# A change to a kernel

A Trainium2 kernel in raw Bass. Each change is traced through the code before it is run; then its result is given, and at the end why.

## The inputs

From the reference program:

~~~python
D_MODEL = 1024
BATCH = 1
SEQ = 1024
DEPTH = 1
CHUNK = 64
Q_BLOCK = 128
NORM_EPS = 1e-6
GDN_HEADS = 4
GDN_HEAD_DIM = 128
GDN_WIDTH = GDN_HEADS * GDN_HEAD_DIM
CONV_WIDTH = 4
MLA_HEADS = 8
MLA_NOPE_DIM = 64
MLA_ROPE_DIM = 32
MLA_V_DIM = 64
MLA_Q_RANK = 256
MLA_KV_RANK = 128
MLA_WIDTH = MLA_HEADS * MLA_V_DIM
ROPE_THETA = 10000.0
MIX_WIDTH = GDN_WIDTH + MLA_WIDTH
D_FF = 4 * D_MODEL
IN_SIZES = (GDN_WIDTH, GDN_WIDTH, GDN_WIDTH, GDN_WIDTH, GDN_HEADS, GDN_HEADS,
            MLA_Q_RANK, MLA_KV_RANK, MLA_ROPE_DIM)
IN_WIDTH = 4 * GDN_WIDTH + 2 * GDN_HEADS + MLA_Q_RANK + MLA_KV_RANK + MLA_ROPE_DIM
CONV_WIDTH_2 = 512
CONV_GROUPS = 8
CONV_TAPS = 3
N_HEADS = 8
HEAD_DIM = 64
ATTN_WIDTH = N_HEADS * HEAD_DIM
D_FF_2 = 4 * D_MODEL
N_MOD = 6
EPS = 1e-6
IN_COLS = 3 * CONV_WIDTH_2 + 3 * ATTN_WIDTH + 2 * D_MODEL
_drawn_inputs = setup_inputs
def setup_inputs(seed=0):
    out = dict(first_inputs(seed))
    for name, value in second_inputs(seed + 1).items():
        if name != "x":
            out[name + "_2"] = value
    return out
def setup_inputs(seed=0):
    import zlib
    import numpy as np
    out = dict(_drawn_inputs(seed))
    spreads = {}
    factors = {'q_norm': 3.555,
     'b_ada_2': 5.437,
     'g_post_mix_2': 4.236,
     'g_pre_mlp_2': 4.196,
     'g_post_mlp_2': 4.137}
    for name, (base, spread) in spreads.items():
        noise = np.random.default_rng([zlib.crc32(name.encode()), seed]).standard_normal(out[name].shape)
        drawn = base * np.exp(spread * noise) if base else spread * noise
        out[name] = __import__('jax').numpy.asarray(drawn.astype(out[name].dtype))
    for name, factor in factors.items():
        out[name] = (out[name] * factor).astype(out[name].dtype)
    return out
~~~

## The kernel

This version passes the check below. Parts that the changes do not touch are left out, as marked.

~~~python
import math
from contextlib import ExitStack
import concourse.bass as bass
import numpy as np
from concourse import mybir
F32 = mybir.dt.float32
F32R = mybir.dt.float32r
I32 = mybir.dt.int32
ALU = mybir.AluOpType
ACT = mybir.ActivationFunctionType
AX_X = mybir.AxisListType.X
P = 128
# ... lines 13 to 16 left out
HALF = 512
# ... lines 18 to 28 left out
Q_RANK = 256
KV_RANK = 128
ROPE_THETA = 10000.0
GATE_COL = 3 * GDN_W
TAIL_COL = 4 * GDN_W
TAIL_W = 2 * GDN_HEADS + Q_RANK + KV_RANK + ROPE
LAT_CQ = 2 * GDN_HEADS
LAT_CKV = LAT_CQ + Q_RANK
LAT_KR = LAT_CKV + KV_RANK
GDN_PANELS = 3 * GDN_HEADS
CONV2 = 512
CONV2_TAPS = 3
CONV2_PANELS = CONV2 // P
CONV2_ORDER = (1, 2, 0)
SB_HEADS = 8
SB_DIM = 64
IN2_Q = 3 * CONV2
IN2_K = IN2_Q + 512
IN2_V = IN2_K + 512
IN2_GA = IN2_V + 512
IN2_GB = IN2_GA + D
N_MOD = 6
FFN_STEPS = D_FF // 256
FFN_CHUNKS = FFN_STEPS // 4
ADA_TILES = N_MOD * KD
UP_FIRST = (1, 5, 6, 2, 7)
UP_LAST = (5, 6, 2, 7, 3, 4)
UP_EARLY = (1, 5, 6, 2, 7, 4, 3)
def up_order():
    order = [(0, p) for p in UP_FIRST]
    for u in range(1, FFN_STEPS):
        order += [(u, 1), (u - 1, 4), (u - 1, 3)]
        order += [(u, p) for p in (UP_FIRST[1:] if u < FFN_STEPS - 1 else UP_LAST)]
    return order
UP_ORDER = up_order()
UP_AT = {x: n for n, x in enumerate(UP_ORDER)}
UP_PREP = [(0, p) for p in UP_EARLY] + [(1, 1)] + UP_ORDER[8:]
UP_READY = {x: n + 1 for n, x in enumerate(UP_PREP)}
UP_SLOTS = 8
UP_TOTAL = len(UP_ORDER)
UP_BANK = {1: 0, 6: 0, 7: 0, 4: 0, 2: 1, 5: 2, 3: 2}
COPY_AT = {x: n + 1 for n, x in enumerate(x for x in UP_ORDER if x[1] in (1, 6, 7, 4))}
OUT_AFTER = {2: 2, 7: 5, 3: 3}
def up_outs(n):
    if n < 0:
        return ()
    u, p = UP_ORDER[n]
    if u == FFN_STEPS - 1 and p == 3:
        return ((u, 5), (u, 3))
    return ((u, OUT_AFTER[p]),) if p in OUT_AFTER and (u, p) != (FFN_STEPS - 1, 7) else ()
def up_adds(n):
    u, p = UP_ORDER[n] if n < len(UP_ORDER) else (0, 0)
    return ((u, {5: 1, 6: 2, 7: 3, 3: 4}[p]),) if p in (5, 6, 7, 3) and n >= UP_SLOTS else ()
OUT_ORDER = [x for n in range(len(UP_ORDER)) for x in up_outs(n)]
OUT_AT = {x: n + 1 for n, x in enumerate(OUT_ORDER)}
SUM_ORDER = [(0, 1), (0, 2), (0, 3), (0, 4)] + [x for n in range(len(UP_ORDER)) for x in up_adds(n)]
SUM_AT = {x: n + 1 for n, x in enumerate(SUM_ORDER)}
ADA_SHARE = [3, 4] * 6 + [3, 3]
DOWN_ORDER = (1, 2, 5, 6, 3, 7, 4)
DOWN_GROUP = {1: 0, 2: 0, 6: 0, 5: 1, 3: 1, 7: 1, 4: 1}
DOWN_TOTAL = 7 * FFN_CHUNKS
LATER = {
    "up_prod": ("mla_scores", 64), "down_done": ("mla_turned", 96), "early_prod": ("mla_pv", 32), "up_hi_done": ("mla_exp_done", 66),
    "down_hi": ("mla_pt_done", 96), "up_copied": ("conv_tanh_done", 12), "early_copied": ("decay_done", 8), "t_hi_done": ("o_inter_done", 16),
    "up_squared": ("o_ss_done", 9), "early_squared": ("lat_done", 8), "up_lo_done": ("s_dec_done", 15), "up_sum_done": ("level_done", 40),
    "down_t_lo": ("o_rstd_done", 8), "down_t_sum": ("p_decay_done", 8), "up_out": ("v_new_done", 16), "up_hid": ("gdn_turn_read", 24),
# ... lines 95 to 101 stand in the diff
    first = sum(ADA_SHARE[:s])
    return range(first, first + (ADA_SHARE[s] if s < len(ADA_SHARE) else 0))
def ada_part_tiles(u, p):
    if u >= 2 and p in (1, 5):
        return ada_tiles(u - 2)[:2] if p == 1 else ada_tiles(u - 2)[2:]
    return ()
def ada_step_tile(u, p):
    n = {1: 0, 5: 1, 2: 2, 7: 3}.get(p)
    return ada_tiles(u - 1)[n:n + 1] if 1 <= u <= len(ADA_SHARE) and n is not None else ()
def down_before(i):
    group = DOWN_GROUP[DOWN_ORDER[i % 7]]
    return next((n for n in range(i - 1, -1, -1) if DOWN_GROUP[DOWN_ORDER[n % 7]] == group), None)
SB_PAIRS = SB_HEADS // 2
SB_ITEMS = 2 * NT
SB_SLOTS = 4
SB_LAG_TURN, SB_LAG_PV = 2, 4
SB_MASKED = -1e30
SB_ORDERS = ((3, 4, 2, 5, 1, 6, 0, 7),) * 3 + ((3, 4, 2, 7, 1, 6, 0, 5),)
SB_ROUND = 4
SB_PIECES = 3 * NT // 2
SB_SHARE = ((0, 1), (2, 3), (4, 5), (6, 7), (0, 1), (2, 3), (4, 5), (6, 7),
            (0, 1), (2, 3), (4, 5), (6, 7), (0, 1, 2), (3, 4, 5), (6, 7), ())
def sb_groups(s):
    first = sum(u // 2 // 4 + 1 for u in range(s))
    return range(first, first + s // 2 // 4 + 1)
SB_GROUPS = sb_groups(SB_ITEMS - 1)[-1] + 1
def sb_tile(i, s):
    return SB_ORDERS[i][s // 2]
def sb_width(i, s, f):
    return min(HALF, (sb_tile(i, s) + 1) * P - f * HALF)
def sb_pieces(s):
    return 1 + s // 2 % 2
def sb_turns(s):
    first = 6 * (s // SB_ROUND) + (0, 1, 2, 4)[s % SB_ROUND]
    return range(first, first + sb_pieces(s))
def sb_turn_position(g):
    i, rest = divmod(g, SB_GROUPS)
    return NT * i + next(s // 2 for s in range(SB_ITEMS) if rest in sb_turns(s))
def sb_piece(u, f):
    return 3 * (u // 2) + u % 2 + f
def sb_read(i, u, h, f):
    return 2 * SB_PIECES * i + 6 * (u // 2) + 2 * (u % 2) + (1 + u % 2) * h + f + 1
def sb_column(i, t):
    u = SB_ORDERS[i].index(t)
    return sorted(SB_ORDERS[i][u // 4 * 4:u // 4 * 4 + 4]).index(t) * P
def sb_runs(i, half):
    tiles = sorted(SB_ORDERS[i][4 * half:4 * half + 4])
    cuts = [n for n in range(4) if n == 0 or tiles[n] != tiles[n - 1] + 1] + [4]
    return [(tiles[a] * P, a * P, (b - a) * P) for a, b in zip(cuts, cuts[1:])]
def sb_group_tile(g):
    i, rest = divmod(g, SB_GROUPS)
    return NT * i + next(s // 2 for s in range(SB_ITEMS) if rest in sb_groups(s))
GDN_PAIRS = NT // 2
GDN_BLOCKS = 2 * GDN_HEADS // 2
GDN_FIRST_BANKS = (4, 0)
def gdn_blocks():
    return [(h, c, g) for h in range(2) for c in range(2) for g in range(2)]
def gdn_half(g):
    return slice(g * CHUNK, (g + 1) * CHUNK)
MLA_PAIRS = MLA_HEADS // 2
MLA_CHUNKS = 6
MLA_STEPS = (0, 1, 3, 4, 5, 7)
MLA_BANKS = (1, 3, 1, 3, 7, 7)
MLA_FIRST_BANKS = (7, 0, 1, 2, 3, 6)
MLA_FIRST_FEATS = (2, 4, 4, 4, 5, 6)
LAT_GROUPS = ((0, 0), (1, 0), (0, 1), (1, 1), (2, 0), (2, 1), (3, 0), (3, 1))
# ... lines 168 to 226 left out
    def __init__(self, sem, total, raws, his, los, after=None):
# ... lines 228 to 269 left out
    def link(self, ins):
        ins.then_inc(self.s, 1)
        self.n += 1
        self.eng.wait_ge(self.s, self.base + self.n)
# ... lines 274 to 279 left out
def two_blocks(nc, d, out):
    ctx = ExitStack()
    with ctx:
        sems = {}
        def sem(name):
            first = LATER[name][0] if name in LATER else name
            if first not in sems:
                sems[first] = ctx.enter_context(nc.semaphore(first))
            return sems[first]
# ... lines 289 to 406 left out
        x_acc = sb("x_acc", 193, [P, 4, HALF])
# ... lines 408 to 445 left out
        FFN_NORMS = [(tag, t) for part in (EARLY, LATE) for tag in ("ffn_post", "n3") for t in part]
        NORM_ORDER = [("n1", t) for t in range(NT)]
        for halves in (("mix_post", "n2"), None, ("mix_post2", "n4")):
            NORM_ORDER += [(tag, t) for part in (EARLY, LATE) for tag in halves for t in part] if halves else FFN_NORMS
# ... lines 450 to 519 left out
        def _(sp):
# ... lines 521 to 546 left out
            sp.dma_start(a_log_b[:], d["a_log"][0].partition_broadcast(P)).then_inc(sem("gdn_vec_in"), 16)
            sp.dma_start(dt_b[:], d["dt_bias"][0].partition_broadcast(P)).then_inc(sem("gdn_vec_in"), 16)
            sp.dma_start(out_norm_row[:], d["gdn_out_norm"][0].partition_broadcast(P)).then_inc(sem("gdn_vec_in"), 16)
# ... lines 550 to 559 left out
            for i in range(MLA_PAIRS):
                if i == 1:
                    R2.panel_done(sp, 0, GDN_PANELS - 1)
                    sp.dma_start(w_kv[:], d["w_kv_up"][0]).then_inc(sem("w_kv_in"), 16)
# ... lines 564 to 584 left out
                    sp.dma_start(mix_post_row[:], d["mix_post_norm"][0].partition_broadcast(P)).then_inc(sem("post_gain_in"), 16)
            def ffn_loads(run, ring, up, down):
                n0, i0 = UP_TOTAL * run, DOWN_TOTAL * run
                def spill(tiles):
                    for t in tiles:
                        sp.wait_ge(sem("resid_done"), 2 * NT * run + t + 1)
                        sp.dma_start(mid_d[run][t], resid[:, t, :]).then_inc(sem("mid_stored"), 16)
                def up_load(u):
                    sp.dma_start(up_raw[u % 2][:], up[:, :, 2 * u * P:2 * (u + 1) * P]).then_inc(sem(f"up_raw_in{u % 2}"), 16)
                spill(EARLY)
                sp.wait_ge(ring.split_done, ring.SLOTS + ring.base + (16 if run else 14))
                up_load(0)
                spill(LATE)
                sp.wait_ge(sem("t_lo_done"), FROM["t_lo_done"] + 14 * run + 7)
                up_load(1)
                def ada_load(n):
                    if n < ADA_TILES:
                        if n > 1:
                            sp.wait_ge(sem("ada_sum"), n - 1)
                        sp.dma_start(ada[n % 2][:], w_ada[:, :, n * P:(n + 1) * P]).then_inc(sem(f"ada_in{n % 2}"), 16)
                if run == 0:
                    sp.wait_ge(ring.split_done, ring.SLOTS + ring.base + 16)
                    ada_load(0)
                    ada_load(1)
                for u in range(FFN_STEPS):
                    tiles = ada_tiles(u - 1) if run == 0 and u else ()
                    for m in tiles[:1]:
                        ada_load(m + 2)
                    if u + 2 < FFN_STEPS:
                        sp.wait_ge(sem("up_lo_done"), FROM["up_lo_done"] + n0 + UP_READY[u, 4])
                        up_load(u + 2)
                    for m in tiles[1:]:
                        ada_load(m + 2)
                hid = hid_d[run].rearrange("(s j) p c -> p s j c", j=2)
                w = down.rearrange("(s j) p n -> p s j n", j=2)
                def a_load(c, n):
                    j, q = n % 10 - 1, n // 10 - 1
                    sp.dma_start(down_a[n], hid[:, 4 * c:4 * c + 4, j, q * HALF:(q + 1) * HALF]).then_inc(sem(f"down_a_in{n}"), 16)
                def b_load(c, n):
                    j, q = n // 10 - 1, n % 10 - 1
                    sp.dma_start(down_b[n], w[:, 4 * c:4 * c + 4, j, q * HALF:(q + 1) * HALF]).then_inc(sem(f"down_b_in{n}"), 16)
                def chunk_stored(c):
                    hid_stored(sp, run, 4 * c + 2)
                    hid_stored(sp, run, 4 * c + 3)
                def split(i):
                    sp.wait_ge(sem("down_t_lo"), FROM["down_t_lo"] + i0 + i + 1)
                last = FFN_STEPS - 1
                sp.wait_ge(sem("up_lo_done"), FROM["up_lo_done"] + n0 + UP_READY[last - 1, 4])
                b_load(0, 11)
                sp.wait_ge(sem("hid_early_stored"), FROM["hid_early_stored"] + 32 * (run + 1))
                chunk_stored(0)
                sp.wait_ge(sem("up_prod"), FROM["up_prod"] + n0 + UP_AT[last - 1, 3] + 1)
                a_load(0, 11)
                sp.wait_ge(sem("up_prod"), FROM["up_prod"] + n0 + UP_AT[last, 6] + 1)
                a_load(0, 12)
                sp.wait_ge(sem("up_prod"), FROM["up_prod"] + n0 + UP_AT[last, 7] + 1)
                b_load(0, 21)
                a_load(0, 21)
                b_load(0, 12)
                a_load(0, 22)
                b_load(0, 22)
                for c in range(1, FFN_CHUNKS):
                    i = 7 * (c - 1)
                    split(i + 2)
                    b_load(c, 11)
                    chunk_stored(c)
# ... lines 651 to 656 stand in the diff
                    b_load(c, 12)
                    split(i + 6)
                    b_load(c, 21)
                    a_load(c, 22)
                for i, tiles in ((4, (6, 7)), (5, (0, 1, 4, 5)), (6, (2, 3))):
                    split(DOWN_TOTAL - 7 + i)
                    for t in tiles:
                        sp.dma_start(resid[:, t, :], mid_d[run][t]).then_inc(sem(f"x_in{t}"), 16)
            ffn_loads(0, R3, w_up, w_down)
            sp.wait_ge(sem("down_t_lo"), FROM["down_t_lo"] + DOWN_TOTAL - 4)
            def w2_panel(col, j):
                return w_in2[:, :, bass.ds(col + j * P, P)]
            def conv_loads(i, slabs=range(3)):
                for j in slabs:
                    R5.load(sp, 3 * i, j, panel_view, w2_panel(CONV2_ORDER[j] * CONV2, i))
            conv_loads(0, range(2))
            sp.wait_ge(sem("ada_used"), N_MOD * KD + 2)
            conv_loads(0, range(2, 3))
            with sp.Fori(0, CONV2_PANELS - 1) as i:
                conv_loads(i + 1)
            def merge_loads(ring, gate_col, proj, i, slabs=range(4)):
                for j in slabs:
                    if j < 2:
                        ring.load(sp, 4 * i, j, panel_view, w2_panel(gate_col, 2 * i + j))
                    else:
                        ring.load(sp, 4 * i, j, lambda raw: raw[:, 0:HALF].rearrange("p (k n) -> p k n", n=P),
                                  proj[:, :, bass.ds((2 * i + j - 2) * P, P)])
            sp.wait_ge(sem("resid_done"), 2 * NT)
            merge_loads(R6, IN2_GA, w_pc, 0)
            with sp.Fori(0, KD // 2 - 1) as i:
                merge_loads(R6, IN2_GA, w_pc, i + 1)
            for j in range(4):
                R7.load(sp, 0, j, half_view(HALF), w_in2[:, 2 * j:2 * j + 2, IN2_V:IN2_V + HALF])
            with sp.Fori(0, SB_HEADS // 2) as i:
                R8.load(sp, 2 * i, 0, panel_view, w2_panel(IN2_Q, i))
                R8.load(sp, 2 * i, 1, panel_view, w2_panel(IN2_K, i))
            merge_loads(R9, IN2_GB, w_pa, 0, range(2))
            sp.wait_ge(sem("sb_o_done"), SB_HEADS + 2)
            merge_loads(R9, IN2_GB, w_pa, 0, range(2, 4))
            with sp.Fori(0, KD // 2 - 1) as i:
                merge_loads(R9, IN2_GB, w_pa, i + 1)
            for m in range(16):
                projection_load(R10, w_out2, m)
            ffn_loads(1, R10, w_up2, w_down2)
            out_tiles = out[0].rearrange("(t p) d -> t p d", p=P)
            for t in range(NT):
                sp.wait_ge(sem("resid_done"), 3 * NT + t + 1)
                sp.dma_start(out_tiles[t], resid[:, t, :]).then_inc(sem("out_stored"), 16)
            sp.wait_ge(sem("out_stored"), NT * 16)
        @block.gpsimd
        def _(pool):
            R1.credit(pool)
            pool.sem_inc(sem("conv_done"), 1)
            pool.sem_inc(sem("conv_in_done"), 2)
            pool.sem_inc(sem("ss_gdn_done"), 2)
            for name, credit in (("proj_read", 1), ("mla_o_done", 1),
                                 ("mla_exp_done", 2)):
                pool.sem_inc(sem(name), credit)
            for name, credit in (("kk_prod", 1), ("o_taken", 1), ("o_ss_done", 1), ("ada_used", 2), ("ada_read", 1), ("c2_cg_read", 1), ("c2_v_done", 1), ("c2_y_done", 1),
                                 ("m_gate_read", 2), ("m_done", 2), ("sb_o_done", 2)):
                pool.sem_inc(sem(name), credit)
            pch = Chain(pool, sem("pool_chain"))
            pch.link(pool.memset(half_neg[:], -0.5))
            def norm_rstd(tag, tiles):
                for t in tiles:
                    n, col = NORM_AT[tag, t], slice(t, t + 1)
                    pool.wait_ge(sem("norm_sq_done"), n + 1)
                    pool.tensor_scalar(mean_sq[:, col], ssq[:, col], 1.0 / D, EPS, ALU.mult, ALU.add)\
                        .then_inc(sem("norm_mean_done"), 1)
                    pool.wait_ge(sem("norm_mean_done"), n + 1)
                    pool.tensor_tensor(rstd[:, col], mean_sq[:, col], half_neg[:, 0:1], ALU.pow)\
                        .then_inc(sem("norm_rstd_done"), 1)
            norm_rstd("n1", EARLY)
            for m in range(8):
                R1.split(pool, 0, m // R1.nraw, m, 2 * T_COLS[m // 4][1])
# ... lines 732 to 769 left out
                pool.tensor_tensor(o_rstd[:], o_ms[:], half_neg[:, 0:GDN_HEADS], ALU.pow).then_inc(sem("o_rstd_done"), 1)
# ... lines 771 to 783 left out
                                .then_inc(sem("p_decay_done"), 1)
# ... lines 785 to 815 left out
            for tag, t in FFN_NORMS:
                norm_rstd(tag, [t])
                if (tag, t) in (("n3", 3), ("ffn_post", NT - 1)):
                    if tag == "n3":
                        pool.wait_ge(sem("down_t_lo"), FROM["down_t_lo"] + DOWN_TOTAL)
                    R5.split(pool, 0, 0, 0 if tag == "n3" else 1)
            pool.wait_ge(sem("down_done"), FROM["down_done"] + 4 * DOWN_TOTAL)
# ... lines 823 to 846 left out
        def _(pe):
# ... lines 848 to 1044 left out
            pe.wait_ge(sem("w_kv_in"), 16)
# ... lines 1046 to 1094 left out
            def gdn_state_products(i, k):
                a, c = k // 2, k % 2
                pe.wait_ge(sem("state_done"), 4 * i + k + 1)
                pe.wait_ge(sem("wu_done"), 4 * i + 2 * a + 2)
# ... lines 1099 to 1147 left out
            def gdn_pair(i):
                more = i < GDN_PAIRS - 1
                if i:
                    pe.wait_ge(sem("wu_done"), 4 * i)
# ... lines 1152 to 1180 left out
                for a in range(2):
                    pe.wait_ge(sem("t_last_done"), 2 * i + a + 1)
                    pe.wait_ge(sem("gdn_turn_read"), 6 * i + 3 * a + 3)
                    if a:
                        pe.wait_ge(sem("wu_done"), 4 * i + 1)
# ... lines 1186 to 1211 left out
            for k in range(4):
                gdn_state_products(GDN_PAIRS - 1, k)
                pe.wait_ge(sem("gdn_out_done"), len(EARLY))
                pe.wait_ge(sem("wu_done"), 4 * GDN_PAIRS - (2 if k == 0 else 0))
# ... lines 1216 to 1248 left out
            def ffn(run, pre):
                n0, i0 = UP_TOTAL * run, DOWN_TOTAL * run
# ... lines 1251 to 1313 left out
                for c in range(FFN_CHUNKS):
                    for e in range(7):
# ... lines 1316 to 1324 left out
                        for t in range(4):
# ... lines 1326 to 1329 left out
                            if (before := down_before(i)) is not None:
                                pe.wait_ge(sem("down_taken"), FROM["down_taken"] + 2 * (i0 + before) + t // 2 + 1)
# ... lines 1332 to 1477 left out
        def _(act):
# ... lines 1479 to 1673 left out
            def gdn_pair(i):
# ... lines 1675 to 1690 left out
                for a in range(2):
                    act.wait_ge(sem("wu_prod"), 4 * i + 2 * a + 1)
                    act.copy(w_t[a][:].rearrange("p (g h) t -> p g (h t)", g=2), ps[:, 2:4, 0:2 * P]).then_inc(sem("wu_done"), 1)
                    act.wait_ge(sem("wu_prod"), 4 * i + 2 * a + 2)
                    act.copy(gdn_flat(u_s[a]), ps[:, a, :]).then_inc(sem("wu_done"), 1)
# ... lines 1696 to 1825 left out
            def scale_ada(n):
                act.wait_ge(sem(f"ada_in{n % 2}"), 16 * (n // 2 + 1))
                for k in range(KD):
                    ins = act.activation(ada[n % 2][:, k, :], ada[n % 2][:, k, :], ACT.Copy, scale=vec2[:, N_BADA + k:N_BADA + k + 1])
                ins.then_inc(sem("ada_scaled"), 1)
            def ffn_up(run, ring):
                n0, c0, o0 = UP_TOTAL * run, 4 * FFN_STEPS * run, 3 * FFN_STEPS * run
                def store(u):
                    act.wait_ge(sem("up_squared"), FROM["up_squared"] + FFN_STEPS * run + u + 1)
                    act.wait_ge(sem("up_hid"), FROM["up_hid"] + o0 + max(OUT_AT[u, 3], OUT_AT[u, 5]))
                    if u == 0:
                        act.dma_start(hid_d[run][0:2, :, HALF:].rearrange("j p c -> p j c"), up_hid[0][:, :, HALF:]).then_inc(sem("hid_stored0"), 16)
                    else:
                        act.dma_start(hid_d[run][2 * u:2 * u + 2].rearrange("j p c -> p j c"), up_hid[u % 2][:]).then_inc(sem(f"hid_stored{u % 2}"), 16)
                def copy(u, p):
                    n = COPY_AT[u, p]
                    bank = ps[:, up_bank(u, p), :]
                    cols = slice(0 if u else 256, HALF)
                    act.wait_ge(sem("up_prod"), FROM["up_prod"] + n0 + UP_AT[u, p] + 1)
                    if p == 4:
                        if u >= 2:
                            hid_stored(act, run, u - 2)
                        to = hid_cols(u, 1, 0) if u else up_hid[0][:, 1, HALF:HALF + 256]
                        src = bank.rearrange("p (h c) -> p h c", h=2) if u else bank[:, cols]
                        act.activation(to, src, ACT.Relu).then_inc(sem("up_copied"), 1)
                        act.wait_ge(sem("up_copied"), FROM["up_copied"] + c0 + n)
                        act.activation(to, to, ACT.Square).then_inc(sem("up_squared"), 1)
                    else:
                        if u >= 2:
                            act.wait_ge(sem("up_out"), FROM["up_out"] + o0 + OUT_AT[u - 2, {1: 2, 6: 3, 7: 5}[p]])
                        act.copy(up_part[u % 2][p][:, cols], bank[:, cols]).then_inc(sem("up_copied"), 1)
                ahead = 6
                for n, (u, p) in enumerate(UP_ORDER):
                    if p in (1, 6, 7, 4):
                        copy(u, p)
                    if (u, p) == (FFN_STEPS - 1, 6):
                        down_hi(run, 0)
                    if p == (5 if u == FFN_STEPS - 1 else 6) and u:
                        store(u - 1)
                    if 8 <= n + ahead < UP_TOTAL:
                        up_hi_part(run, ring, *UP_ORDER[n + ahead])
                    if run == 0:
                        for m in ada_step_tile(u, p):
                            scale_ada(m)
                        if (u, p) == (FFN_STEPS - 1, 7):
                            act.wait_ge(sem("ada_used"), ADA_TILES + 2)
                            act.copy(mod[:], ps[:, 6, 0:ADA_TILES]).then_inc(sem("ada_read"), 1)
                store(FFN_STEPS - 1)
            def down_hi(run, i):
                c, e, i0 = i // 7, i % 7, DOWN_TOTAL * run
                a, b = down_sources(e)
                loaded = 16 * (FFN_CHUNKS * run + c + 1)
                if i >= 2:
                    act.wait_ge(sem("down_done"), FROM["down_done"] + 4 * (i0 + i - 1))
                else:
                    act.wait_ge(sem("up_prod"), FROM["up_prod"] + UP_TOTAL * run + UP_AT[FFN_STEPS - 1, 3 if i else 5] + 1)
                if e in (0, 1, 6):
                    act.wait_ge(sem(f"down_a_in{a}"), loaded)
                else:
                    act.wait_ge(sem("down_s_sum"), FROM["down_s_sum"] + 4 * (FFN_CHUNKS * run + c) + (None, None, 1, 2, 3, 4)[e])
                act.copy(down_ops[i % 2]["s_hi"], down_a[a]).then_inc(sem("down_hi"), 1)
                if e in (0, 1, 4):
                    act.wait_ge(sem(f"down_b_in{b}"), loaded)
                else:
                    act.wait_ge(sem("down_t_sum"), FROM["down_t_sum"] + 4 * (FFN_CHUNKS * run + c) + (None, None, 1, 2, None, 3, 4)[e])
                act.copy(down_ops[i % 2]["t_hi"], down_b[b]).then_inc(sem("down_hi"), 1)
# ... lines 1892 to 1897 stand in the diff
            for i in range(1, DOWN_TOTAL):
                down_hi(0, i)
            def spill(t):
                act.dma_start(x1_spill[t], resid[:, t, :]).then_inc(sem("x1_stored"), 16)
            def shift_norm(h, ks=None):
                norm_full("n3", h, act_hi, lambda k: scale2[:, k:k + 1], lambda k: mod[:, k:k + 1], ks=ks)
            for tag, t in FFN_NORMS:
                if tag == "ffn_post":
                    if t == 6:
                        act.wait_ge(sem("mod_scales_done"), 1)
                        shift_norm(0, range(4))
                    ffn_square(0, tag, t, junk_ffn)
                    if t == NT - 1:
                        shift_norm(0, range(4, KD))
                    continue
                act.wait_ge(sem("resid_done"), NT + t + 1)
                spill(t)
                norm_square(tag, t, resid, junk_ffn)
                if t % 4:
                    norm_scale(tag, t - 1)
                if t == 3:
                    norm_scale(tag, t)
            norm_scale("n3", NT - 1)
            shift_norm(1)
            with act.Fori(0, CONV2_PANELS) as i:
                R5.panel_done(act, 3 * i, 0)
                act.wait_ge(sem("c2_v_done"), i + 1)
                act.copy(cg_t[:], ps[:, 0:2, :].rearrange("p b n -> p (b n)")).then_inc(sem("c2_cg_read"), 1)
                act.wait_ge(sem("c2_y_done"), i + 2)
                act.copy(y_hi[:, i, :], conv2_y[:]).then_inc(sem("c2_hi_done"), 1)
            def merge_gates(ring, run, gates):
                with act.Fori(0, KD // 2) as i:
                    for j in range(2):
                        ring.panel_done(act, 4 * i, j)
                        act.wait_ge(sem("m_done"), 2 * i + (KD * run + j + 1))
                        act.activation(gates[j][:], ps[:, MERGE_GATES[run][j]:MERGE_GATES[run][j] + 2, :].rearrange("p b n -> p (b n)"), ACT.Tanh,
                                       scale=0.5).then_inc(sem("m_gate_read"), 1)
            merge_gates(R6, 0, conv_gate)
            for t in range(NT):
                if t < NT - 1:
                    act.wait_ge(sem("v2_prod"), t + 1)
                else:
                    R7.panel_done(act, 0, 3)
                act.copy(v2[:, t, :, :].rearrange("p h e -> p (h e)"), ps[:, t, :]).then_inc(sem("v2_done"), 1)
            act.preload_act_table_set("sigmoid_and_others")
            z_scale = float(SB_DIM) ** -0.5
            def sb_take_projection(i, n):
                j, h = n // 2, n % 2
                if h == 0:
                    act.wait_ge(sem("panel_half"), 2 * i + (GDN_PANELS + j + 1))
                else:
                    R8.panel_done(act, 2 * i, j)
                act.activation((q2, k2)[j][i % 2][:, h * HALF:(h + 1) * HALF], ps[:, 7 if i else 4 + n, :], ACT.Copy, scale=(z_scale, 1.0)[j])\
                    .then_inc(sem("proj_read"), 1)
            def sb_betas(i, s, before):
                u, h = s // 2, s % 2
                if slot := lagged(i, before, s, SB_ROUND, SB_ITEMS):
                    act.wait_ge(sem("sb_turned"), SB_GROUPS * slot[0] + (sb_turns(slot[1])[-1] + 1))
                for f in range(sb_pieces(s)):
                    w, q = sb_width(i, s, f), sb_piece(u, f)
                    z = ps[:, 2 * (q % 2) + h, 0:w]
                    cols = slice(f * HALF, f * HALF + w)
                    if f + 1 == sb_pieces(s):
                        act.wait_ge(sem("sb_masked"), NT * i + u + 1)
                    else:
                        act.wait_ge(sem("sb_scores"), 2 * (SB_PIECES * i + q + 1))
# ... lines 1964 to 2017 left out
            for i in range(1, DOWN_TOTAL):
# ... lines 2019 to 2022 left out
        def _(dve):
# ... lines 2024 to 2051 left out
            dve.wait_ge(sem("gdn_vec_in"), 48)
# ... lines 2053 to 2068 left out
            for part in TWO_PI_PARTS:
                ch.link(dve.scalar_tensor_tensor(trig[rot, :], turns[rot, :], -part, src[rot, :], ALU.mult, ALU.add))
# ... lines 2071 to 2258 left out
                dve.wait_ge(sem("o_rstd_done"), t + 1)
# ... lines 2260 to 2273 left out
                dve.wait_ge(sem("p_decay_done"), t + 1)
# ... lines 2275 to 2456 left out
            def ffn_up(run, ring):
# ... lines 2458 to 2462 left out
                def output(u, p):
                    part, (j, q) = {2: 1, 5: 7, 3: 6}[p], {2: (0, 0), 5: (1, 1), 3: (0, 1)}[p]
                    first = p
                    dve.wait_ge(sem("up_prod"), FROM["up_prod"] + n0 + UP_AT[u, first] + 1)
                    dve.wait_ge(sem("up_copied"), FROM["up_copied"] + c0 + COPY_AT[u, part])
                    if u >= 2:
                        hid_stored(dve, run, u - 2)
                    bank, part_t = ps[:, up_bank(u, first), :], up_part[u % 2][part]
                    if u:
                        h = hid_cols(u, j, q)
                        bank, other = (x.rearrange("p (h c) -> p h c", h=2) for x in (bank, part_t[:]))
                    else:
                        h, bank, other = up_hid[0][:, j, HALF + 256 * q:HALF + 256 * (q + 1)], bank[:, 256:], part_t[:, 256:]
                    if (u, p) == (last, 3):
                        ch.link(dve.tensor_tensor(h, ps[:, up_bank(u, 5), :].rearrange("p (h c) -> p h c", h=2), other, ALU.add))
                        other = h
                    dve.tensor_tensor(h, bank, other, ALU.add).then_inc(sem("up_out"), 1)
                    square(u, p, h)
                for n, (u, p) in enumerate(UP_ORDER):
                    if (u, p) == (last, 7):
                        down_lo(run, 0, "s")
                    for x in up_outs(n - 1):
                        output(*x)
                    if (u, p) == (last, 7):
                        down_lo(run, 0, "t")
                    for x in up_adds(n + 7):
                        up_add(run, ring, *x)
                    if n == 0 or n >= 3 and n + 5 < UP_TOTAL:
                        up_low(run, *UP_ORDER[n + 5])
                    if run == 0:
                        for m in ada_step_tile(*UP_ORDER[n - 1]) if n else ():
                            modulation(m)
            def down_lo(run, i, sides="st"):
                ops, sources = down_ops[i % 2], down_sources(i % 7)
                for n, side in enumerate("st"):
                    if side in sides:
                        dve.wait_ge(sem("down_hi"), FROM["down_hi"] + 2 * (DOWN_TOTAL * run + i) + n + 1)
                        dve.tensor_tensor(ops[side + "_lo"], (down_a, down_b)[n][sources[n]], ops[side + "_hi"].bitcast(F32), ALU.subtract)\
                            .then_inc(sem(f"down_{side}_lo"), 1)
            def down_s(run, c, s):
                n, out, x, y, op = {1: (1, 0, 21, 22, ALU.add), 2: (2, 0, 0, 11, ALU.subtract),
                                    4: (3, 12, 12, 0, ALU.subtract), 3: (4, 21, 11, 21, ALU.subtract)}[s]
                if s < 3:
                    for name in (x, y) if s == 1 else (11,):
                        dve.wait_ge(sem(f"down_a_in{name}"), 16 * (FFN_CHUNKS * run + c + 1))
                if run or c or n > 1:
                    dve.wait_ge(sem("down_s_sum"), FROM["down_s_sum"] + 4 * (FFN_CHUNKS * run + c) + n - 1)
                dve.tensor_tensor(down_a[out], down_a[x], down_a[y], op).then_inc(sem("down_s_sum"), 1)
            def down_t(run, c, s):
                out, x, y = {1: (0, 12, 11), 2: (0, 22, 0), 3: (12, 22, 12), 4: (21, 21, 0)}[s]
                if s < 3:
                    for name in (x, y) if s == 1 else (x,):
                        dve.wait_ge(sem(f"down_b_in{name}"), 16 * (FFN_CHUNKS * run + c + 1))
                if run or c or s > 1:
                    dve.wait_ge(sem("down_t_sum"), FROM["down_t_sum"] + 4 * (FFN_CHUNKS * run + c) + s - 1)
                dve.tensor_tensor(down_b[out], down_b[x], down_b[y], ALU.subtract).then_inc(sem("down_t_sum"), 1)
            def down_home(p, t):
                if p in (1, 6):
                    return x_acc[:, t:t + 2, :]
                row, f = {2: (0, 0), 3: (0, 1), 4: (1, 0), 5: (1, 1), 7: (1, 1)}[p]
                return acc[:, 4 * row + t:4 * row + t + 2, f * HALF:(f + 1) * HALF]
            def down_take(run, i, t):
                p, c = DOWN_ORDER[i % 7], i // 7
                i0 = DOWN_TOTAL * run
                banks = ps[:, 4 * DOWN_GROUP[p] + t:4 * DOWN_GROUP[p] + t + 2, :]
                dve.wait_ge(sem("down_done"), FROM["down_done"] + 4 * (i0 + i) + t + 2)
                if c == 0 and p not in (6, 7):
                    ins = dve.tensor_copy(down_home(p, t), banks)
                else:
                    if t == 0:
                        dve.wait_ge(sem("down_taken"), FROM["down_taken"] + 2 * (i0 + i - (3 if p in (6, 7) else 4 if p in (1, 5) else 7)) + 2)
                    ins = dve.tensor_tensor(down_home(p, t), banks, down_home(p, t), ALU.add)
# ... lines 2535 to 2552 stand in the diff
                        return
                    down_lo(run, i + 1)
# ... lines 2555 to 2560 stand in the diff
                        hid_stored(dve, run, FFN_STEPS - 2)
                    down_take(run, i, 0)
                    if i == 0:
                        dve.wait_ge(sem("up_prod"), FROM["up_prod"] + UP_TOTAL * (run + 1))
                        down_s(run, 0, 1)
                    elif i % 7 == 0:
                        down_t(run, i // 7, 1)
                    down_take(run, i, 2)
                    if i == last + 3:
                        down_t(run, FFN_CHUNKS - 1, 4)
                    if i == 0:
                        hid_stored(dve, run, FFN_STEPS - 1)
                        down_t(run, 0, 1)
                    elif run == 0 and i == last - 1:
                        modulation_scales()
# ... lines 2576 to 2592 stand in the diff
                down_take(run, last + 6, 2)
                if run == 0:
                    norm_split("n3", 0, act_hi, act_lo, ks=range(4))
                ffn_finish(run, tag, row, 4)
                ffn_finish(run, tag, row, 5)
                if run == 0:
                    norm_split("n3", 0, act_hi, act_lo, ks=range(4, KD))
                ffn_finish(run, tag, row, 6)
                ffn_finish(run, tag, row, 7)
            def modulation_scales():
                dve.wait_ge(sem("ada_read"), 2)
                ch.link(dve.tensor_tensor(mod[:], mod[:], vec2[:, 0:N_BADA], ALU.add))
                for n, (gain, col) in enumerate(((V_GPREMIX2, KD), (V_GPREMLP2, 4 * KD))):
                    ch.link(dve.scalar_tensor_tensor(scale2[:, n * KD:(n + 1) * KD], mod[:, col:col + KD], 1.0,
                                                     vec[:, gain:gain + KD], ALU.add, ALU.mult))
                dve.sem_inc(sem("mod_scales_done"), 1)
            ffn_up(0, R3)
            ffn_down(0, "ffn_post", ffn_post_row)
            norm_split("n3", 1, act_hi, act_lo)
            dve.wait_ge(sem("turn_split"), TURNS["n3"] + 2 * KD)
            ch.link(dve.memset(vpad[:, 0:CONV2_TAPS - 1], 0.0))
            with dve.Fori(0, CONV2_PANELS) as i:
                ch.loop(i, 3)
                def tap(w):
                    return vec[:, bass.ds(V_CONV2 + w * CONV2_PANELS + i, 1)]
                R5.panel_done(dve, 3 * i, 1)
                dve.wait_ge(sem("c2_cg_read"), i + 2)
                dve.tensor_tensor(vpad[:, CONV2_TAPS - 1:], ps[:, 2:4, :].rearrange("p b n -> p (b n)"), cg_t[:], ALU.mult)\
                    .then_inc(sem("c2_v_done"), 1)
                dve.wait_ge(sem("c2_v_done"), i + 2)
                ch.link(dve.tensor_scalar(conv2_y[:], vpad[:, 0:SEQ], tap(0), None, ALU.mult))
                for w in range(1, CONV2_TAPS):
                    ch.link(dve.scalar_tensor_tensor(conv2_y[:], vpad[:, w:w + SEQ], tap(w), conv2_y[:], ALU.mult, ALU.add))
                R5.panel_done(dve, 3 * i, 2)
                dve.tensor_tensor(conv2_y[:], ps[:, 4:6, :].rearrange("p b n -> p (b n)"), conv2_y[:], ALU.mult)\
                    .then_inc(sem("c2_y_done"), 1)
                dve.wait_ge(sem("c2_hi_done"), i + 1)
                dve.wait_ge(sem("c2_y_done"), i + 2)
                dve.tensor_tensor(y_lo[:, i, :], conv2_y[:], y_hi[:, i, :].bitcast(F32), ALU.subtract)\
                    .then_inc(sem("c2_split"), 1)
                dve.wait_ge(sem("c2_split"), i + 1)
            ch.end(CONV2_PANELS)
            dve.wait_ge(sem("x1_stored"), 16 * NT)
            with dve.Fori(0, KD // 2) as i:
                for j in range(2):
                    R6.panel_done(dve, 4 * i, 2 + j)
                    dve.wait_ge(sem("m_gate_read"), 2 * i + (j + 3))
                    dve.scalar_tensor_tensor(merged[:, 2 * i + j, :], conv_gate[j][:], 1.0,
                                             ps[:, MERGE_PROJS[0][j]:MERGE_PROJS[0][j] + 2, :].rearrange("p b n -> p (b n)"), ALU.add, ALU.mult)\
                        .then_inc(sem("m_done"), 1)
            def sb_mask(i, u):
                q, col = sb_piece(u, u % 2), SB_ORDERS[i][u] * P % HALF
                diagonal = ps[:, 2 * (q % 2):2 * (q % 2) + 2, col:col + P]
                dve.wait_ge(sem("sb_scores"), 2 * (SB_PIECES * i + q + 1))
                dve.tensor_tensor(diagonal, diagonal, consts[:, C_KEYCAP:C_KEYCAP + P].unsqueeze(1).broadcast_to([P, 2, P]), ALU.add)\
                    .then_inc(sem("sb_masked"), 1)
            def sb_weights(i, s):
                n, u = (sb_tile(i, s) + 1) * P, s // 2
                rest, w = sb_rest[s % 2], sb_w[s % SB_ROUND]
                dve.wait_ge(sem("sb_beta_done"), sb_read(i, u, s % 2, u % 2))
                ch.link(dve.tensor_tensor_scan(rest[:, 0:n][:, ::-1], rest[:, 0:n][:, ::-1], rest[:, 0:n][:, ::-1], 1.0, ALU.mult, ALU.bypass))
                dve.tensor_tensor(w[:, 0:n - 1], w[:, 0:n - 1], rest[:, 1:n], ALU.mult).then_inc(sem("sb_arg_done"), 1)
            sb_mask(0, 0)
            for i in range(SB_PAIRS):
                for u in range(NT):
                    sb_weights(i, 2 * u)
# ... lines 2659 to 2725 left out
~~~

## The check

Each version is built for the chip and then run in the instruction-level simulator with its race detector on. The run must end, and the outputs must be finite and agree with the reference within bounds. A version can fail by a data race, a semaphore race, a deadlock, NaN or inf, wrong values, a read of memory that it has not written, or a refusal by the build. The simulator fills memory that was never written with NaN and refuses most reads of bytes that still belong to an earlier tile.

## Change 1, to the kernel above

~~~diff
--- before.py
+++ after.py
@@ -95,7 +95,7 @@
     "early_out": ("a_t_done", 8), "early_hid": ("tr0_done", 8), "t_lo_done": ("t_last_done", 8), "t_sum_done": ("mla_max_done", 65),
     "down_s_lo": ("gdn_out_done", 8), "down_s_sum": ("o_taken", 9), "down_taken": ("conv_silu_done", 12), "ada_scaled": ("tail_prod", 7),
     "mid_stored": ("consts_in", 16), "hid_early_stored": ("pos_in", 16), "up_raw_in0": ("vec_in", 160), "up_raw_in1": ("mla_w_in", 640),
-    "hid_stored0": ("w_kv_in", 16), "hid_stored1": ("gdn_vec_in", 48),
+    "x_added": ("wu_done", 16), "hid_stored0": ("w_kv_in", 16), "hid_stored1": ("gdn_vec_in", 48),
 }
 FROM = {name: count for name, (first, count) in LATER.items()}
 def ada_tiles(s):
@@ -651,6 +651,7 @@
                     split(i + 4)
                     a_load(c, 11)
                     a_load(c, 12)
+                    sp.wait_ge(sem("down_t_sum"), FROM["down_t_sum"] + 4 * (FFN_CHUNKS * run + c - 1) + 3)
                     b_load(c, 22)
                     split(i + 5)
                     a_load(c, 21)
@@ -1892,6 +1893,7 @@
             def ffn_square(run, tag, t, place):
                 last = DOWN_TOTAL * run + DOWN_TOTAL - 7
                 act.wait_ge(sem("down_taken"), FROM["down_taken"] + 2 * (last + (4 if t < 4 else 6)) + t % 4 // 2 + 1)
+                act.wait_ge(sem("x_added"), FROM["x_added"] + 3 * run + (1 if t < 4 else 3))
                 norm_square(tag, t, acc, place)
             out_projection(R3, 0, "mix_post", "n2", lambda k: vec[:, V_FFNPRE + k:V_FFNPRE + k + 1])
             act.dma_start(ffn_post_row[:], d["ffn_post_norm"][0].partition_broadcast(P)).then_inc(sem("post_gain_in"), 16)
@@ -2535,18 +2537,15 @@
                 ins.then_inc(sem("down_taken"), 1)
             def down_x(run, row, f):
                 part = acc[:, 4 * row:4 * row + 4, f * HALF:(f + 1) * HALF]
-                ch.link(dve.tensor_tensor(part, part, x_acc[:], ALU.add))
+                dve.tensor_tensor(part, part, x_acc[:], ALU.add).then_inc(sem("x_added"), 1)
             def ffn_down(run, tag, row):
                 last = DOWN_TOTAL - 7
                 def prepare(i):
                     c, e = i // 7, i % 7
                     if e == 0 and c:
                         down_s(run, c, 1)
-                    elif e == 2:
-                        down_s(run, c, 4)
                     elif e == 3:
                         down_s(run, c, 3)
-                        down_t(run, c, 3)
                     elif e == 4 and i < last:
                         down_t(run, c, 4)
                     if i + 1 == DOWN_TOTAL:
@@ -2555,6 +2554,10 @@
                     if e == 1:
                         down_s(run, c, 2)
                         down_t(run, c, 2)
+                    elif e == 2:
+                        down_s(run, c, 4)
+                    elif e == 3:
+                        down_t(run, c, 3)
                 for i in range(last + 4):
                     prepare(i)
                     if i == 1:
@@ -2576,17 +2579,19 @@
                 if run == 0:
                     dve.wait_ge(sem("post_gain_in"), 32)
                 prepare(last + 4)
-                dve.wait_ge(sem("down_taken"), FROM["down_taken"] + 2 * (DOWN_TOTAL * run + last + 3) + 2)
-                down_x(run, 0, 1)
                 for t in (0, 2):
                     down_take(run, last + 4, t)
+                dve.wait_ge(sem("down_taken"), FROM["down_taken"] + 2 * (DOWN_TOTAL * run + last + 4) + 2)
+                down_x(run, 0, 1)
                 prepare(last + 5)
                 down_x(run, 1, 1)
+                dve.wait_ge(sem("x_added"), FROM["x_added"] + 3 * run + 2)
                 down_take(run, last + 5, 0)
                 ffn_finish(run, tag, row, 0)
                 down_take(run, last + 5, 2)
                 down_x(run, 1, 0)
                 ffn_finish(run, tag, row, 1)
+                dve.wait_ge(sem("x_added"), FROM["x_added"] + 3 * run + 3)
                 down_take(run, last + 6, 0)
                 ffn_finish(run, tag, row, 2)
                 ffn_finish(run, tag, row, 3)
~~~

### Trace

1. The diff, hunk by hunk.
 - `LATER` gains `x_added` on semaphore `wu_done`, base 16.
 - SP waits on `down_t_sum` before `b_load(c, 22)`.
 - `ffn_square` also waits on `x_added`.
 - `down_x` increments `x_added` instead of linking the chain.
 - `prepare` moves S4 (`down_s(4)`) and T3 (`down_t(3)`) behind `down_lo(i + 1)`.
 - The tail puts the takes of item last+4 before `down_x(0,1)`, and adds `x_added` waits +2 and +3.
 - Buffers: `down_a`, `down_b`, `acc`, `x_acc`.

2. Is base 16 right? ACT's `gdn_pair` increments `wu_done` twice for each `a`: 4 per pair, 4 pairs, so 16. PE's last wait is `4 * GDN_PAIRS` = 16. No printed credit names `wu_done`, and no other `LATER` entry uses it. The GDN output precedes the FFN in the data, so ACT's increments and PE's waits come before DVE's first `x_added`. Run 0 takes the value to 19 and run 1 to 22; `3 * run` fits both.

3. S sums per chunk. The order is S1 (e=0, n=1), S2 (e=1, n=2), `down_s(4)` (e=2, n=3), `down_s(3)` (e=3, n=4), and each waits for the previous count. `down_hi` needs count 3 for e=4. DVE reaches `down_lo(4)` in prepare e=3, after S4 was issued in prepare e=2. Count 4 for e=5 is issued at e=3, and `down_lo(5)` comes at e=4. No cycle forms.

4. Does S4 overwrite a live operand? It writes a12 and reads a0 (S2). a12 raw feeds an earlier item, and `down_lo` of that item waits for `down_hi`, so ACT has read it. S2 in a0 is only read. The next write of a0 is S1 of the next chunk. Reload of a12 waits `split(i + 4)`: that low part follows ACT's high copy, which itself needed count 3. Closed.

5. T sums. T1 comes between the takes at e=0, T2 at e=1, T3 at e=3 after `down_lo(4)`, and T4 at e=4 (last chunk: after the takes of last+3). The counts are 1, 2, 3, 4 in order. `down_hi` for e=5 needs 3, and `down_lo(5)` is issued after T3; e=6 needs 4, and `down_lo(6)` follows T4. In the last chunk T4 at last+3 follows `prepare(last+3)`, which issued T3.

6. T3 reads b22 and b12 and writes b12. Can the reload of b22 overtake T3, now that `split(i + 4)` no longer follows it? For c=1, run 0, SP waits base + 4·0 + 3, which is exactly T3 of chunk 0. For c=2 it is base + 7. Run 1 adds 4·FFN_CHUNKS. b12 is reloaded after that wait and after `split(i + 5)`, when T3's result has been consumed. SP's wait needs nothing that SP loads later for that chunk: T3 uses operands already loaded.

7. Tail arithmetic. `x_acc` holds P1+P6 and is final after last+3. Product 3 goes to acc row 0, f=1, by addition, so adding `x_acc` after the take gives the same sum apart from rounding. The removed wait for last+3 goes with `down_x(0,1)`. The new one, `2 * (... + last + 4) + 2`, is later on the same count and covers both the `x_acc` writes and the take of product 3. The takes at t=0 and t=2 touch disjoint tiles. Their older writer is seven items back, awaited in `down_take`.

8. The chain link used to make each `down_x` visible. The Trainium skill's VectorE page says DRAIN does not make a same-engine read-after-write safe, so each reader needs a wait.
 - `down_x(1,1)` writes row 1, f=1; take(last+5) adds there after `x_added` +2. Its input from product 5 was taken at last+2, under the last+4 wait.
 - `ffn_finish(0)` reads row 0 after +2, which includes +1.
 - `down_x(1,0)` is followed by take(last+6) after +3; before that only the finishes of row 0 run.
 - The chain count drops on both sides, since `link` increments and counts together.

9. ACT side. For t<4, `ffn_square` needs last+4 taken and `x_added` +1; row 0, f=1 is final only after that `down_x`, so the wait closes it. For t≥4 it needs last+6 taken and +3, so both halves of row 1 are final. Could ACT and DVE block each other? `ffn_finish(0)` presumably needs ACT's square for tile 0, which needs only +1, issued earlier. Squares of t≥4 need +3, issued before `ffn_finish(1)`. The body of `ffn_finish` is left out.

10. PE and the last items: `down_lo(last+6)` in prepare(last+5) needs item last+4 done by PE, which its takes have already required. Run 1's first copy into `x_acc` comes long after +3 of run 0.

11. No fault emerges. The riskiest access is the reload of b22 against T3, closed by SP's new `down_t_sum` wait; next is ACT's read of row 0 after `down_x(0,1)`, closed by `x_added` +1. The forecast is a pass, with the left-out `ffn_finish` as the remaining doubt.

Verdict before the run: it passes the check (chance of passing: 88 in 100).

### Result

The version failed with a data race.

~~~text
RaceCondition: Single-core race (core 0)
WRITE(resid_73) without proper synchronization with prior op READ(down_b22_257) which is DVE instruction #1220, but this WRITE is only synchronized with DVE instructions through #1219. The current op is SDMA packets on HWDGE queue of SP (qSPDynamicHW) engines 0,1,2,3,4,5,6,7,8,9,10,11,12,13,14,15 (#213 on engine 0).
Prior Instruction I-23422 : DVE TensorTensor wait:S[p_decay_done]>=22 out=[dt.float32@down_b12_256_set:[[2048, 128], [1, 2048]]] in=[dt.float32@down_b22_257_set:[[2048, 128], [1, 2048]], dt.float32@down_b12_256_set:[[2048, 128], [1, 2048]]] op=AluOpType.subtract  update:S[p_decay_done]++1
Current Instruction I-707 :  SP DMACopy wait:S[o_rstd_done]>=34 out=[dt.float32@resid_73_set+6144:[[8192, 128], [1, 1024]]] in=[dt.float32@mid_spill0_set+786432:[[1024, 128], [1, 1024]]] queue=qSPDynamicHW mode=Copy oob_is_err=True cce_op=AluOpType.bypass single_packet=False ant_dge_precooked=True  update:S[x_in6]+=16
~~~

## Trying a fix

The current operation is SP's refill of `resid` tile 6 (`x_in6`). It waits for `o_rstd_done` >= 34: `down_t_lo` has base 8, and `split(DOWN_TOTAL - 7 + 4)` adds 26. The prior one is T3, `down_t(run, c, 3)`, reading b22; its `p_decay_done` >= 22 is base 8 + 4·3 + 2, the last chunk of run 0. The change moved T3 behind `down_lo(i + 1)`, so count 34 no longer covers T3, one DVE instruction later. Step 6 closed this for `b_load(c, 22)`, but the refills after the last chunk reuse b22's bytes under the old wait. SP must wait for T3's own count, 23 in run 0 and 39 in run 1, before the refills. A wait there serves both runs and keeps T3's new place; S4 still precedes `down_lo` of item 4.

~~~diff
--- before.py
+++ after.py
@@ -660,4 +660,5 @@
                     b_load(c, 21)
                     a_load(c, 22)
+                sp.wait_ge(sem("down_t_sum"), FROM["down_t_sum"] + 4 * (FFN_CHUNKS * run + FFN_CHUNKS - 1) + 3)
                 for i, tiles in ((4, (6, 7)), (5, (0, 1, 4, 5)), (6, (2, 3))):
                     split(DOWN_TOTAL - 7 + i)
~~~

The wait orders every refill of `resid` after T3 of the last chunk. T3 needs only b22 and b12, which SP has already loaded, so no cycle forms; T4's increment waits for the count that SP waits for, so the count stays ordered. T4 still precedes `down_lo` of item last+5. The remaining risk is a second fault that the first hid, in the reordered tail with `x_added` or in the left-out `ffn_finish`. Chance of passing: 82 in 100.

The patched version passed the check.

The pass confirms that the added wait closes the race on b22 without deadlock; the patched version was not run on a chip. The patch cures the fault: T3 keeps its new place, and only the refills of `resid` are held until T3 of the last chunk is done. What it takes away is the start of the refills beside that T3, which for tile 6 is the reported race itself. No other printed place needs mending.

## Why change 1 failed

The rule is that a wait on an engine's count does not cover what that engine does after the counted increment. Before the change T3 stood in front of `down_lo(run, i + 1)` in `prepare(24)`, so `split(25)` covered it without naming it. The result on a chip could be wrong too: the Trainium skill's overview calls unsynced concurrent access to the same memory a real hazard, and `resid` data could replace what T3 still reads.

The trace in hindsight. The forecast was wrong. Step 6 asked the right question, whether a write into b22 can overtake T3, but worked it through only for `b_load(c, 22)`. It assumed that a later load under the name `down_b22` was the only overwrite. No step visited the loop `for i, tiles in ((4, (6, 7)), (5, (0, 1, 4, 5)), (6, (2, 3)))`.

That loop is printed. `spill` stores `resid` to `mid_d` before the down phase, and the reload is held behind individual down items. Such gating suggests that the operands occupy `resid` space; the allocation itself is not printed, but the message sets the write of `resid` tile 6 against the read of b22, so the two share bytes.

Step 11 called the b22 reload the riskiest access and closed it with the new wait, which covers T3 of chunks 0 to 2 but not of the last. Step 5 is also loose on one point, without effect on the verdict: T1 stands between the takes only for the later chunks, while in chunk 0 the `if i == 0:` branch issues `down_t(run, 0, 1)` after both takes. The counts 16, 19 and 22 of `x_added` hold on recount, and the patched version passed with them.

To carry over. When a read is moved behind the instruction whose increment released its buffer, check every wait on that count, above all the last-trip reloads under another name that may share the bytes, and not only the next load of the same buffer.
